# A change to a kernel

A Trainium2 kernel in raw Bass. Each change is traced through the code before it is run; then its result is given, and at the end why.

## The inputs

From the reference program:

~~~python
D_MODEL = 1024
BATCH = 1
SEQ = 512
DEPTH = 2
N_MIXERS = 2
D_FF = 2816
EPS = 1e-6
A_HEADS = 4
A_DK = 128
A_DV = 256
A_QK = A_HEADS * A_DK
A_V = A_HEADS * A_DV
A_CONV = 4
A_CHUNK = 64
A_PROJ = 2 * A_QK + 2 * A_V + 2 * A_HEADS
B_HEADS = 4
B_DH = 128
B_DV = 2 * B_DH
B_QK = B_HEADS * 2 * B_DH
B_V = B_HEADS * B_DV
B_PROJ = 2 * B_QK + B_V
ROPE_THETA = 500000.0
ROPE_DIM = B_DH // 4
Q_BLOCK = 128
N_A = (DEPTH + 1) // 2
N_B = DEPTH // 2
kernel_name = "hybrid_mlstm_diffattn_macaron_adaln"
_drawn_inputs = setup_inputs
def setup_inputs(seed: int = 0) -> dict:
    key = jax.random.key(seed)
    ks = jax.random.split(key, 24)
    f32 = jnp.float32
    def nrm(k, shape, scale):
        return jax.random.normal(k, shape, f32) * scale
    x = nrm(ks[0], (BATCH, SEQ, D_MODEL), 1.0)
    c = nrm(ks[1], (BATCH, D_MODEL), 1.0)
    offs = jax.random.randint(ks[2], (BATCH, 1), 0, 1024, dtype=jnp.int32)
    positions = (offs + jnp.arange(SEQ, dtype=jnp.int32)[None, :]).astype(jnp.int32)
    ada_w = nrm(ks[3], (DEPTH, D_MODEL, 9 * D_MODEL), 0.3 * D_MODEL ** -0.5)
    ada_base = jnp.zeros((DEPTH, 3, 3, D_MODEL), f32).at[:, :, 2, :].set(1.0)
    ada_b = (ada_base + nrm(ks[4], (DEPTH, 3, 3, D_MODEL), 0.02)).reshape(DEPTH, 9 * D_MODEL)
    norm_g = 1.0 + nrm(ks[5], (DEPTH, 3, D_MODEL), 0.02)
    ffn_w13 = nrm(ks[6], (DEPTH, 2, D_MODEL, 2 * D_FF), D_MODEL ** -0.5)
    ffn_w2 = nrm(ks[7], (DEPTH, 2, D_FF, D_MODEL), D_FF ** -0.5)
    a_w_in = nrm(ks[8], (N_A, D_MODEL, A_PROJ), D_MODEL ** -0.5)
    a_conv_w = nrm(ks[9], (N_A, A_CONV, 2 * A_QK), A_CONV ** -0.5)
    a_conv_b = nrm(ks[10], (N_A, 2 * A_QK), 0.02)
    i_bias = nrm(ks[11], (N_A, A_HEADS), 0.1)
    f_bias = jnp.linspace(3.0, 6.0, A_HEADS, dtype=f32)[None, :] + nrm(ks[12], (N_A, A_HEADS), 0.1)
    a_b_if = jnp.concatenate([i_bias, f_bias], axis=-1)
    a_norm_g = 1.0 + nrm(ks[13], (N_A, A_V), 0.02)
    a_w_out = nrm(ks[14], (N_A, A_V, D_MODEL), A_V ** -0.5)
    b_w_in = nrm(ks[15], (N_B, D_MODEL, B_PROJ), D_MODEL ** -0.5)
    b_lam = nrm(ks[16], (N_B, 4, B_DH), 0.1)
    b_norm_g = 1.0 + nrm(ks[17], (N_B, B_DV), 0.02)
    b_w_out = nrm(ks[18], (N_B, B_V, D_MODEL), B_V ** -0.5)
    final_g = 1.0 + nrm(ks[19], (D_MODEL,), 0.02)
    return {"x": x, "c": c, "positions": positions, "ada_w": ada_w, "ada_b": ada_b,
            "norm_g": norm_g, "ffn_w13": ffn_w13, "ffn_w2": ffn_w2,
            "a_w_in": a_w_in, "a_conv_w": a_conv_w, "a_conv_b": a_conv_b, "a_b_if": a_b_if,
            "a_norm_g": a_norm_g, "a_w_out": a_w_out,
            "b_w_in": b_w_in, "b_lam": b_lam, "b_norm_g": b_norm_g, "b_w_out": b_w_out,
            "final_g": final_g}
def setup_inputs(seed=0):
    import zlib
    import numpy as np
    out = dict(_drawn_inputs(seed))
    spreads = {}
    factors = {'a_conv_b': 8.0, 'a_norm_g': 12.773, 'b_norm_g': 23.937, 'final_g': 7.907}
    for name, (base, spread) in spreads.items():
        noise = np.random.default_rng([zlib.crc32(name.encode()), seed]).standard_normal(out[name].shape)
        drawn = base * np.exp(spread * noise) if base else spread * noise
        out[name] = __import__('jax').numpy.asarray(drawn.astype(out[name].dtype))
    for name, factor in factors.items():
        out[name] = (out[name] * factor).astype(out[name].dtype)
    return out
~~~

## The kernel

This version passes the check below. Parts that the changes do not touch are left out, as marked.

~~~python
import math
from contextlib import ExitStack
import numpy as np
import concourse.bass as bass
from concourse import mybir
F32 = mybir.dt.float32
F32R = mybir.dt.float32r
I32 = mybir.dt.int32
ALU = mybir.AluOpType
ACT = mybir.ActivationFunctionType
AX = mybir.AxisListType
P = 128
D = 1024
S = 512
FF = 2816
KT = D // P
FT = FF // P
ST = S // P
HEADS = 4
DK = 128
# ... lines 21 to 23 left out
LAYERS = 2
# ... lines 25 to 28 left out
LAM_INIT = 0.8 - 0.6 * math.exp(-0.3 * 1)
MASKED = -1e30
SLOTS = 4
RAWS = 2
# ... lines 33 to 39 left out
U_F0 = 0
# ... lines 41 to 65 left out
O_FFN = (O_F0, O_F1, O_F2, O_F3)
N_FFN = (0, 2, 3, 5)
SQUARES = (KT + 1, KT + 4, KT + 1, KT + 1, KT + 4, KT + 1)
# ... lines 69 to 75 stand in the diff
Q_B = Q_F2 + 2 * KT
Q_B_OUT = Q_B + 2 * KT
Q_F3 = Q_B_OUT + KT
Q_RESULT = Q_F3 + 2 * KT
Q_IN = (Q_F0, Q_A, Q_F1, Q_F2, Q_B, Q_F3, Q_RESULT)
HALVES = tuple(SQ_BASE[r] - KT * r for r in range(SUBS))
QK_TILE = tuple(8 * (r % 4 // 2) + 2 * (r // 4) + r % 2 for r in range(16))
# ... lines 83 to 85 left out
SLICES = 9 * LAYERS
EARLY = 2
ADA_FIRST = (3, 8, 13)
ADA_LOOP = 5
COLS = {}
# ... lines 91 to 93 left out
    COLS[_name] = _n
# ... lines 95 to 97 left out
def two_pi_parts(step):
    rest, parts = step * TWO_PI, []
    for _ in range(4):
        scale = 2.0 ** (10 - math.floor(math.log2(rest)))
        part = math.floor(rest * scale) / scale
# ... lines 103 to 109 stand in the diff
            return ctx.enter_context(nc.semaphore(name))
        top = [(nc.sbuf_base + 63) // 64 * 64]
        def at(name, shape, dt, offset):
            return nc.alloc_sbuf_tensor_at(name, shape, dt, offset=offset)
        def place(name, shape, dt=F32):
            offset = top[0]
            top[0] += (int(np.prod(shape[1:])) * 4 + 31) // 32 * 32
            return at(name, shape, dt, offset)
        x = place("x", [P, KT, S])
        h_hi = place("h_hi", [P, KT, S], F32R)
        h_lo = place("h_lo", [P, KT, S], F32R)
        raw = [place(f"raw{i}", [P, 1024]) for i in range(RAWS)]
        w_hi = [place(f"w_hi{i}", [P, 1024], F32R) for i in range(SLOTS)]
        w_lo = [place(f"w_lo{i}", [P, 1024], F32R) for i in range(SLOTS)]
        buf = [place(f"buf{i}", [P, S]) for i in range(2)]
        sq = place("sq", [P, S])
        sumsq = place("sumsq", [P, S])
        rstd = place("rstd", [P, S])
        ada_region = top[0]
        ada_raw = [place(f"ada_raw{i}", [P, 1024]) for i in range(2)]
        cond = place("cond", [P, D])
        region = top[0]
        g_hi = place("g_hi", [P, FT, S], F32R)
        g_lo = place("g_lo", [P, FT, S], F32R)
        region_end = top[0]
# ... lines 135 to 140 stand in the diff
        ident = place("ident", [P, P])
        mask_st = place("mask_st", [P, P])
        mask_ts = place("mask_ts", [P, P])
        select = place("select", [HEADS, HEADS, P])
        eps = place("eps", [P, 1])
        std_col = place("std_col", [P, ST])
        inv_col = place("inv_col", [P, ST])
# ... lines 148 to 153 left out
        lam_mul = place("lam_mul", [P, 2])
        lam_exp = place("lam_exp", [P, 2])
        neg_lam = place("neg_lam", [P, 1])
# ... lines 157 to 163 left out
        def carve(parts, start, end):
            made = []
            for name, shape in parts:
                made.append(at(name, shape, F32, start))
# ... lines 168 to 176 stand in the diff
        rows = at("rows", [HEADS, 8, S], F32, region + 3 * 16384)
        WT_OFF = (0, 512, 896, 1152)
        a_wt = carve([("a_wt0", [P, 1280]), ("a_wt1", [P, 1280])], ada_region, region)
        b_qk, b_v, b_o, b_at0, b_at1, b_rot, b_tmp = carve(
# ... lines 181 to 190 left out
        acc = ctx.enter_context(nc.psum_tensor("acc", [P, 4, S], F32))
        outp = ctx.enter_context(nc.psum_tensor("outp", [P, 2, S], F32))
        stat = ctx.enter_context(nc.psum_tensor("stat", [P, S], F32))
        aux = ctx.enter_context(nc.psum_tensor("aux", [P, S], F32))
        raw_loaded = [sem(f"raw_loaded{i}") for i in range(RAWS)]
        hi_ready = sem("hi_ready")
        lo_ready = sem("lo_ready")
        unit_done = sem("unit_done")
# ... lines 199 to 201 left out
        sq_done = sem("sq_done")
        sq_added = sem("sq_added")
        stat_done = sem("stat_done")
        std_ready = sem("std_ready")
        rstd_ready = sem("rstd_ready")
        rstd_spread = sem("rstd_spread")
        scale_ready = sem("scale_ready")
        gate_ready = sem("gate_ready")
        src_ready = sem("src_ready")
        act_hi_ready = sem("act_hi_ready")
# ... lines 212 to 218 stand in the diff
        ada_ready = sem("ada_ready")
        c_loaded = sem("c_loaded")
# ... lines 221 to 231 stand in the diff
        f_arg_ready = sem("f_arg_ready")
        f_log_ready = sem("f_log_ready")
# ... lines 234 to 277 left out
        def head_bank(h, d):
            return outp[:, d, :] if h == HEADS - 1 else (stat, aux)[d][:, :]
        def rstd_bank(half):
            return aux[:, 0:H2] if half == 0 else stat[:, H2:S]
        block = ctx.enter_context(nc.Block())
        @block.sync
# ... lines 284 to 290 stand in the diff
                a = (sl - EARLY) * KT + k
                if a >= 2:
                    sp.wait_ge(ada_used, a + more * KT - 1)
                sp.dma_start(ada_raw[k % 2][:, :], ada[EARLY * KT + a + more * KT])\
                  .then_inc(ada_loaded[k % 2], 16)
            def load13(p, n, more=0):
                load_unit((U_FFN[p] + n, 4 * more), w13[p * N13 + n + 4 * more])
            def ffn(p, first=0):
                U = U_FFN[p]
                def load2(m, o, more=0):
                    n, k0 = W2_SPLIT[m] * P, W2_START[m] * P
                    load_unit((U + N13 + 4 * o + m, 4 * more), w2[p * KT + o + more][:, k0:k0 + n], n)
                def step(i, more, tiles=(), slices=0):
                    each = len(tiles) // 4
                    for n in range(4):
                        load13(p, 4 * i + 4 + n, more)
                        for sl, k in tiles[n * each:(n + 1) * each]:
                            load_ada(sl, k, slices)
                for n in range(first, 4):
                    load13(p, n)
                step(0, 0, [(EARLY, k) for k in range(KT)] if p == 0 else ())
                if p < 3:
                    sl = ADA_FIRST[p]
                    with sp.Fori(0, ADA_LOOP - 1) as i:
                        step(1, 2 * i, [(sl, k) for k in range(4)], i)
                        step(2, 2 * i, [(sl, k) for k in range(4, KT)], i)
                    i = ADA_LOOP - 1
                    step(1 + 2 * i, 0, [(sl + i, k) for k in range(4)])
                    before_w2 = [(sl + i, k) for k in range(4, KT)]
                else:
                    with sp.Fori(0, ADA_LOOP - 1) as i:
                        step(1, 2 * i)
                        step(2, 2 * i)
                    step(2 * ADA_LOOP - 1, 0)
                    before_w2 = ()
                for m in range(4):
                    load2(m, 0)
# ... lines 328 to 345 stand in the diff
            load_unit((U_A + UNITS_A - 1, 0), wa[UNITS_A - 1])
            sp.wait_ge(av_done, HEADS)
            sp.dma_start(cond[:, :], c_row.broadcast_to([P, D])).then_inc(c_loaded, 16)
            ffn(1)
            ffn(2)
# ... lines 351 to 354 left out
            for half in range(2):
                for k in (0, 4):
                    sp.wait_ge(src_ready, Q_IN[SUBS] + 8 * half + k + 4)
                    sp.dma_start(out[k:k + 4, :, tok(half)].rearrange("k p s -> p k s"),
                                 x[:, k:k + 4, tok(half)]).then_inc(stored, 16)
            sp.wait_ge(stored, 16 * 4)
        @block.gpsimd
        def _(pool):
            pool.memset(ident[:, :], 0.0).then_inc(pool_step, 1)
# ... lines 364 to 366 left out
            pool.memset(ones[:, :], 1.0).then_inc(pool_consts, 1)
            pool.memset(eps[:, :], EPS).then_inc(pool_consts, 1)
            pool.wait_ge(pool_step, 4)
            pool.affine_select(out=ident[:, :], in_=ident[:, :], compare_op=ALU.not_equal, fill=1.0,
                               base=0, pattern=[[-1, P]], channel_multiplier=1).then_inc(pool_consts, 1)
            pool.affine_select(out=mask_st[:, :], in_=mask_st[:, :], compare_op=ALU.is_ge, fill=MASKED,
                               base=0, pattern=[[1, P]], channel_multiplier=-1).then_inc(pool_consts, 1)
            pool.affine_select(out=mask_ts[:, :], in_=mask_ts[:, :], compare_op=ALU.is_ge, fill=MASKED,
                               base=0, pattern=[[-1, P]], channel_multiplier=1).then_inc(pool_consts, 1)
            pool.affine_select(out=select[:, :, :], in_=select[:, :, :], compare_op=ALU.not_equal, fill=1.0,
                               base=0, pattern=[[-1, HEADS], [0, P]], channel_multiplier=1)\
                .then_inc(pool_consts, 1)
        @block.tensor
        def _(pe):
            def three(bank, a_hi, a_lo, b_hi, b_lo, start, stop):
                pe.matmul(bank, a_hi, b_hi, start=start, stop=False)
                pe.matmul(bank, a_hi, b_lo, start=False, stop=False)
                return pe.matmul(bank, a_lo, b_hi, start=False, stop=stop)
            def block_of(s, n):
                return w_hi[s][:, n * P:(n + 1) * P], w_lo[s][:, n * P:(n + 1) * P]
# ... lines 387 to 395 left out
            def first_group(U, T, n):
                for half in range(2):
                    t = tok(half)
                    for pair in range(2):
                        for k in range(KT):
                            if pair == 0:
                                pe.wait_ge(act_lo_ready, Q_IN[n] + 8 * half + k + 1)
                            for s in (2 * pair, 2 * pair + 1):
                                if half == 0 and k == 0:
                                    pe.wait_ge(lo_ready, U + s + 1)
                                    take_acc(T, s)
                                last = three(acc[:, s, t], *block_of((U + s) % SLOTS, k),
                                             h_hi[:, k, t], h_lo[:, k, t], k == 0, k == KT - 1)
                                if half == 1 and k == KT - 1:
                                    last.then_inc(unit_done, 1)
                            if half == 0 and pair == 1 and k == KT // 2 - 1:
                                spread_rstd(n, 1)
                        if half == 0 and pair == 0 and n:
                            norm_sum(n, 1)
            def out_first_group(U, T, q, before):
                for s, k in [(s, k) for k in range(KT - 2) for s in range(4)] + \
# ... lines 417 to 421 left out
                    if k == 0:
                        pe.wait_ge(lo_ready, U + s + 1)
                        take_acc(T, s)
                    last = three(acc[:, s, :], *block_of((U + s) % SLOTS, k),
                                 h_hi[:, k, :], h_lo[:, k, :], k == 0, k == KT - 1)
                    if k == KT - 1:
                        last.then_inc(unit_done, 1)
            def v_half(U, T, first):
                for m in range(4):
                    u = U + m
                    s = u % SLOTS
                    pe.wait_ge(lo_ready, u + 1)
                    for tt in range(ST):
                        if m == 0:
                            take_acc(T, first + tt)
                        for k in (2 * m, 2 * m + 1):
                            last = v_product(acc[:, tt, :], tt, k, s)
                    last.then_inc(unit_done, 1)
            def v_product(bank, tt, k, s):
                t, n = slice(tt * P, tt * P + P), k % 2 * 512
                return three(bank, h_hi[:, k, t], h_lo[:, k, t], w_hi[s][:, n:n + 512],
                             w_lo[s][:, n:n + 512], k == 0, k == KT - 1)
            def norm_sum(n, half):
                r = n - 1
                pe.wait_ge(sq_added, ADD_BASE[r] + 1 + (KT if half == 0 else SQUARES[r]))
                for j in (2 * half, 2 * half + 1):
# ... lines 448 to 467 stand in the diff
                        unit(U + 4 + k, 4 * i, acc[:, k, :])
                def out_tile(j, bank, t, use, more=0, hold=False, between=lambda m: None):
                    pe.wait_ge(out_free[bank], O_FFN[p][bank] + 1 + use + more)
                    for m in range(4):
                        base = W + 4 * j + m
                        pe.wait_ge(lo_ready, base + 1 + 8 * more)
                        pe.wait_ge(g_lo_ready, FT * p + W2_START[m] + W2_SPLIT[m])
                        for b in range(W2_SPLIT[m]):
                            kt = W2_START[m] + b
                            last = three(outp[:, bank, t], *block_of(base % SLOTS, b),
                                         g_hi[:, kt, t], g_lo[:, kt, t], kt == 0, kt == FT - 1)
                        if not hold:
                            last.then_inc(unit_done, 1)
                        elif m == 3:
                            last.then_inc(half_done, 1)
                        between(m)
                whole = slice(0, S)
                with pe.Fori(0, KT // 2 - 1) as i:
                    out_tile(0, 0, whole, 0, i)
                    out_tile(1, 1, whole, 0, i)
                out_tile(KT - 2, 0, whole, KT // 2 - 1)
                out_tile(KT - 1, 1, tok(0), KT // 2 - 1, hold=True)
                n = N_FFN[p] + 1
                def norm_first_half(m):
                    if m == 0:
                        norm_sum(n, 0)
                    if m == 1:
                        spread_rstd(n, 0)
                out_tile(KT - 1, 0, tok(1), KT // 2, between=norm_first_half)
                if p == 3:
                    norm_sum(n, 1)
                    spread_rstd(n, 1)
# ... lines 500 to 519 left out
            def mixer_a():
                U, T = U_A, T_A
# ... lines 522 to 607 left out
            def mixer_b():
                U, T = U_B, T_B
# ... lines 610 to 659 left out
                def head_sum(h):
                    pe.wait_ge(b_pair_ready, h + 1)
                    for j in range(ST):
                        last = pe.matmul(stat[:, ST * h + j:ST * h + j + 1],
# ... lines 664 to 689 left out
                    spread_inverse(2)
                    head_sum(3)
# ... lines 692 to 702 stand in the diff
            ffn(2)
            mixer_b()
            ffn(3)
# ... lines 706 to 716 stand in the diff
                    ins = act.activation(h_hi[:, k, t], buf[k % 2][:, t], ACT.Copy)
                else:
                    ins = act.activation(h_hi[:, k, t], buf[k % 2][:, t], ACT.Identity,
# ... lines 720 to 748 stand in the diff
                act.wait_ge(sq_added, ADD_BASE[r] + i + 1 + more)
                act.activation(sq[:, t], xs, ACT.Square).then_inc(sq_done, 1)
            def ffn(p):
                U, T, r = U_FFN[p], T_FFN[p], N_FFN[p]
                def step(i, more):
                    for j in range(2):
                        u, f = U + 4 * i + 2 * j, 2 * i + j
                        F = FT * p + f
                        act.wait_ge(unit_done, u + 1 + 4 * more)
# ... lines 758 to 765 left out
                        act.activation(dst, buf[j][:, :], ACT.Copy).then_inc(g_hi_ready, 1)
                        high_part(u + 5, 4 * more)
                if p == 1:
                    act.wait_ge(c_loaded, 32)
                    act.activation(cond[:, :], cond[:, :], ACT.Silu).then_inc(cond_ready, 1)
# ... lines 771 to 773 left out
                W = U + N13
# ... lines 775 to 806 left out
            def mixer_a():
                U, T = U_A, T_A
                for t in range(8):
                    high_part(U + t + 4)
# ... lines 811 to 816 stand in the diff
                act.activation(rows[:, 6, :], rows[:, 5, :], ACT.Ln, bias=1.0).then_inc(f_log_ready, 1)
                v_evac(U + 9, a_v, 0)
                v_evac(U + 13, a_v, 1)
                act.wait_ge(m_rows_ready, 1)
                act.activation(rows[:, 6, :], rows[:, 5, :], ACT.Exp, scale=-1.0).then_inc(em_row_ready, 1)
                def keep_rows(n, dst):
                    for h in range(HEADS):
                        act.wait_ge(spread_done, 4 * n + h + 1)
                        act.activation(dst[:, h, :], acc[:, h, :], ACT.Copy).then_inc(acc_free[h], 1)
                def o_gate(t):
                    act.wait_ge(unit_done, U + 17 + t + 1)
                    act.activation(a_o[:, t, :], stat[:, :], ACT.Tanh, scale=0.5).then_inc(a_o_ready, 1)
# ... lines 829 to 902 left out
            def mixer_b():
                U, T = U_B, T_B
# ... lines 905 to 976 left out
                for k in range(KT):
# ... lines 978 to 983 left out
                        head_root(3)
                    if k == 5:
# ... lines 986 to 1006 stand in the diff
            norm(4, U_B, ffn(2))
            norm(5, U_F3, mixer_b())
            between = ffn(3)
            root(SUBS, 0)
# ... lines 1011 to 1013 left out
        def _(dve):
            chain = [0]
            def link(ins):
                chain[0] += 1
                ins.then_inc(dve_step, 1)
                dve.wait_ge(dve_step, chain[0])
            def colv(name, k, n=1):
                return col[:, COLS[name] + k:COLS[name] + k + n]
# ... lines 1022 to 1028 stand in the diff
                    dve.wait_ge(act_hi_ready, q + k + 1)
                    hi = h_hi[:, k, t].bitcast(F32)
                    if bias is None:
                        ins = dve.tensor_tensor(h_lo[:, k, t], buf[k % 2][:, t], hi, ALU.subtract)
                    else:
                        ins = dve.scalar_tensor_tensor(out=h_lo[:, k, t], in0=buf[k % 2][:, t],
                                                       scalar=bias[:, k:k + 1], in1=hi,
                                                       op0=ALU.add, op1=ALU.subtract)
                    ins.then_inc(act_lo_ready, 1)
                for k in range(KT + 1):
                    if k < KT:
                        if k >= 2:
                            dve.wait_ge(act_lo_ready, q + k - 1)
# ... lines 1042 to 1046 left out
            def inverse_rms(n, half):
                two = slice(2 * half, 2 * half + 2)
                dve.wait_ge(std_ready, 2 * n + half + 1)
                link(dve.reciprocal(inv_col[:, two], std_col[:, two]))
                dve.tensor_tensor(rstd[:, tok(half)].rearrange("p (j k) -> p j k", k=P),
                                  ident[:, :].unsqueeze(1).broadcast_to([P, 2, P]),
# ... lines 1053 to 1059 stand in the diff
                def modulated(k, half):
                    if half == 0 and k in between:
                        between[k]()
                    if k == 0:
                        dve.wait_ge(rstd_spread, 2 * n + half + 1)
                    dve.scalar_tensor_tensor(out=buf[k % 2][:, tok(half)], in0=x[:, k, tok(half)],
# ... lines 1066 to 1081 stand in the diff
                dve.wait_ge(gate_ready, r + 1)
            def residual(r, i, o, bank, free, t=slice(0, S), more=0, dyn=None, unit=None):
                xs = x[:, o, t] if dyn is None else x[:, bass.ds(dyn, 1), :].rearrange("p a s -> p (a s)")
                g = gate_col[:, o:o + 1] if dyn is None else gate_col[:, bass.ds(dyn, 1)]
                dve.scalar_tensor_tensor(out=xs, in0=bank, scalar=g, in1=xs, op0=ALU.mult, op1=ALU.add)\
# ... lines 1087 to 1099 stand in the diff
                else:
                    dst = ada_v[:, bass.ds(more + sl, 1), :].rearrange("p a s -> p (a s)")
                    b = col[:, bass.ds(8 * more + COLS["ada_b"] + sl * KT, KT)]
                dve.tensor_tensor(dst, ada_sum[:, :], b, ALU.add).then_inc(ada_ready, 1)
# ... lines 1104 to 1112 stand in the diff
            def ffn(p):
                U, T, r = U_FFN[p], T_FFN[p], N_FFN[p]
                def step(i, more, tiles=(), slices=0):
                    each = len(tiles) // 4
                    for j in range(2):
# ... lines 1118 to 1122 left out
                        dve.wait_ge(unit_done, u + 2 + 4 * more)
# ... lines 1124 to 1140 left out
                with dve.Fori(0, ADA_LOOP) as i:
                    if p < 3:
                        sl = ADA_FIRST[p]
# ... lines 1144 to 1149 left out
                W = U + N13
# ... lines 1151 to 1196 left out
            def mixer_a():
                U, T = U_A, T_A
                for t in range(8):
# ... lines 1200 to 1205 left out
                    for back in range(1, TAPS):
                        ins = dve.scalar_tensor_tensor(out=y[:, back:S], in0=p[:, 0:S - back],
# ... lines 1208 to 1315 left out
                def make(t):
# ... lines 1317 to 1329 left out
                    dve.scalar_tensor_tensor(out=buf[t % 2][:, :], in0=a_o[:, t, :],
                                             scalar=ag_col[:, t:t + 1], in1=exp_m[:, h, :],
                                             op0=ALU.mult, op1=ALU.mult).then_inc(src_ready, 1)
# ... lines 1333 to 1346 left out
            def trig_arguments():
                C, Sn, A, B = b_cos[:, :], b_sin[:, :], trig_a[:, :], trig_b[:, :]
                link(dve.tensor_scalar(A, A, math.pi * (1 - 2.0 ** -22), -math.pi * (1 - 2.0 ** -22),
                                       ALU.min, ALU.max))
                dve.tensor_scalar(Sn, A, rope_row[:, 1:2], None, ALU.mult).then_inc(trig_arg, 1)
                link(dve.scalar_tensor_tensor(out=B, in0=A, scalar=-1.0, in1=A, op0=ALU.mult, op1=ALU.min))
# ... lines 1353 to 1358 stand in the diff
                chain[0] += 1
                swap = [(n + HALF) % ROPE_DIM for n in range(ROPE_DIM)]
                def rope(t):
# ... lines 1362 to 1364 left out
                    dve.tensor_tensor(b_tmp[:, :], q, b_cos[:, :], ALU.mult).then_inc(dve_step, 1)
                    chain[0] += 1
                    link(dve.tensor_tensor(b_rot[:, :], b_rot[:, :], b_sin[:, :], ALU.mult))
                    dve.tensor_tensor(q, b_tmp[:, :], b_rot[:, :], ALU.add).then_inc(rope_done, 1)
# ... lines 1369 to 1430 left out
                def make(t):
# ... lines 1432 to 1442 left out
                    dve.scalar_tensor_tensor(out=buf[t % 2][:, :], in0=b_o[:, t, :],
                                             scalar=bg_col[:, t % 2:t % 2 + 1], in1=b_qk[:, 9 + 2 * h, :],
                                             op0=ALU.mult, op1=ALU.mult).then_inc(src_ready, 1)
# ... lines 1446 to 1449 left out
            link(dve.memset(rows_one[:, :], 1.0))
            dve.wait_ge(col_loaded, 16)
# ... lines 1452 to 1478 stand in the diff
            norm(4, U_B, ffn(2))
            norm(5, U_F3, mixer_b())
            between = ffn(3)
            for half in range(2):
# ... lines 1483 to 1485 left out
                dve.wait_ge(rstd_spread, 2 * SUBS + half + 1)
                for k in range(KT):
                    dve.scalar_tensor_tensor(out=x[:, k, tok(half)], in0=x[:, k, tok(half)],
                                             scalar=colv("final_g", k), in1=rstd_bank(half),
                                             op0=ALU.mult, op1=ALU.mult).then_inc(src_ready, 1)
# ... lines 1491 to 1497 left out
def kernel(**inputs):
# ... lines 1499 to 1507 left out
    cols = np.concatenate([
# ... lines 1509 to 1512 left out
    inv_freq = (ROPE_THETA ** (-np.arange(0, ROPE_DIM, 2, dtype=np.float64) / ROPE_DIM)).astype(np.float32)
    rope_rows = np.stack([np.concatenate([inv_freq, inv_freq]),
# ... lines 1515 to 1520 stand in the diff
        "rope_rows": rope_rows,
        "positions": a["positions"],
        "ada": a["ada_w"].reshape(LAYERS, D, 9, KT, P).transpose(0, 2, 3, 4, 1).reshape(SLICES * KT, P, D),
        "w13": a["ffn_w13"].reshape(4, KT, P, 2, FT, P).transpose(0, 4, 3, 2, 1, 5).reshape(4 * N13, P, D),
        "w2": a["ffn_w2"].reshape(4, FT, P, KT, P).transpose(0, 3, 2, 1, 4).reshape(4 * KT, P, FF),
        "wa": np.concatenate([tiles(w_in[:, 0:1024]), tiles(gates), v_units(w_in[:, 1024:2048]),
                              tiles(w_in[:, 2048:3072]), tiles(a["a_w_out"][0])]),
        "wb": np.concatenate([qk[0:4], v[0:4], qk[4:16], v[4:8], tiles(a["b_w_out"][0])]),
# ... lines 1529 to 1537 left out
~~~

## The check

Each version is built for the chip and then run in the instruction-level simulator with its race detector on. The run must end, and the outputs must be finite and agree with the reference within bounds. A version can fail by a data race, a semaphore race, a deadlock, NaN or inf, wrong values, a read of memory that it has not written, or a refusal by the build. The simulator fills memory that was never written with NaN and refuses most reads of bytes that still belong to an earlier tile.

## Change 1, to the kernel above

~~~diff
--- before.py
+++ after.py
@@ -69,7 +69,7 @@
 SQ_BASE = tuple(sum(SQUARES[:r]) for r in range(SUBS))
 ADD_BASE = tuple(SQ_BASE[r] + r for r in range(SUBS))
 Q_F0 = 0
-Q_A = Q_F0 + 2 * KT
+Q_A = Q_F0 + KT
 Q_A_OUT = Q_A + 2 * KT
 Q_F1 = Q_A_OUT + KT
 Q_F2 = Q_F1 + 2 * KT
@@ -103,7 +103,7 @@
         parts.append(part)
         rest -= part
     return parts
-def build_trunk(nc, xT, c_row, cols, gate_bias, rope_rows, positions, ada, w13, w2, wa, wb, out):
+def build_trunk(nc, xT, x_rows, c_row, cols, gate_bias, rope_rows, positions, ada, w13, w2, wa, wb, out):
     ctx = ExitStack()
     with ctx:
         def sem(name):
@@ -135,6 +135,8 @@
         col = place("col", [P, N_COLS])
         ada_v = place("ada_v", [P, SLICES, KT])
         ada_sum = place("ada_sum", [P, KT])
+        early_sum = place("early_sum", [P, EARLY, KT])
+        tok_sum = place("tok_sum", [P, ST])
         scale_col = place("scale_col", [P, KT])
         gate_col = place("gate_col", [P, KT])
         ones = place("ones", [P, P])
@@ -168,9 +170,10 @@
                 start += int(np.prod(shape[1:])) * 4
             assert start <= end, (parts, start - end)
             return made
-        early_ada, x_sq = carve(
-            [("early_ada", [P, EARLY * KT, 1024]), ("x_sq", [P, KT, S])],
+        early_ada, x_tok, raw2, raw3 = carve(
+            [("early_ada", [P, KT, EARLY, 1024]), ("x_tok", [P, ST, D]), ("raw2", [P, 1024]), ("raw3", [P, 1024])],
             region, region_end)
+        early_raw = (raw2, raw3)
         a_qk, a_v, a_o, a_h, neg_m, exp_m = carve(
             [("a_qk", [P, 8, S]), ("a_v", [P, ST, 1024]), ("a_o", [P, 8, S]), ("a_h", [P, 8, S]),
              ("neg_m", [P, HEADS, S]), ("exp_m", [P, HEADS, S])], region, region_end)
@@ -212,7 +215,12 @@
         act_lo_ready = sem("act_lo_ready")
         g_hi_ready = sem("g_hi_ready")
         g_lo_ready = sem("g_lo_ready")
-        early_loaded = [sem(f"early_loaded{i}") for i in range(EARLY * KT // 2)]
+        early_loaded = [sem(f"early_loaded{k}") for k in range(KT)]
+        early_raw_loaded = [sem(f"early_raw_loaded{i}") for i in range(2)]
+        early_bias = sem("early_bias")
+        early_ready = sem("early_ready")
+        x_tok_loaded = [sem(f"x_tok_loaded{i}") for i in range(2)]
+        x_tok_summed = sem("x_tok_summed")
         ada_loaded = [sem(f"ada_loaded{i}") for i in range(2)]
         ada_used = sem("ada_used")
         early_used = sem("early_used")
@@ -221,11 +229,12 @@
         col_loaded = sem("col_loaded")
         small_loaded = sem("small_loaded")
         pos_loaded = sem("pos_loaded")
-        x_loaded = sem("x_loaded")
+        x_loaded = [sem(f"x_loaded{i}") for i in range(2)]
         cond_ready = sem("cond_ready")
         pool_consts = sem("pool_consts")
         lam_mul_ready = sem("lam_mul_ready")
         lam_sum_done = sem("lam_sum_done")
+        lam_sum_kept = sem("lam_sum_kept")
         lam_exp_ready = sem("lam_exp_ready")
         lam_ready = sem("lam_ready")
         a_qk_ready = sem("a_qk_ready")
@@ -284,7 +293,12 @@
         def _(sp):
             def load_unit(u, src, n=1024):
                 base, more = u
-                if base >= RAWS:
+                if 2 <= base < 4:
+                    sp.dma_start(early_raw[base - 2][:, :], src).then_inc(early_raw_loaded[base - 2], 16)
+                    return
+                if base in (4, 5):
+                    sp.wait_ge(lo_ready, base - 4 + 1)
+                elif base > 5:
                     sp.wait_ge(lo_ready, base + more - RAWS + 1)
                 sp.dma_start(raw[base % RAWS][:, 0:n], src).then_inc(raw_loaded[base % RAWS], 16)
             def load_ada(sl, k, more=0):
@@ -328,18 +342,34 @@
                     for sl, k in before_w2[m:m + 1]:
                         load_ada(sl, k)
                 if p == 2:
-                    sp.wait_ge(ada_ready, SLICES)
+                    sp.wait_ge(ada_ready, SLICES - EARLY)
                     sp.dma_start(pos_i[:, :], positions.broadcast_to([ROPE_DIM, S])).then_inc(pos_loaded, 16)
                 with sp.Fori(0, KT - 1) as o:
                     for m in range(4):
                         load2(m, 1, o)
-            for c in range(EARLY * KT // 2):
-                if c == KT // 2:
-                    load13(0, 0)
-                    load13(0, 1)
-                sp.dma_start(early_ada[:, 2 * c:2 * c + 2, :],
-                             ada[2 * c:2 * c + 2].rearrange("u p n -> p u n")).then_inc(early_loaded[c], 16)
-            ffn(0, 2)
+            def load_early(k):
+                sp.dma_start(early_ada[:, k, :, :], ada[k:k + KT + 1:KT].rearrange("u p n -> p u n"))\
+                  .then_inc(early_loaded[k], 16)
+            def load_x(i):
+                sp.dma_start(x[:, 4 * i:4 * i + 4, :], xT[:, 4 * i:4 * i + 4, :]).then_inc(x_loaded[i], 16)
+            sp.dma_start(col[:, :], cols).then_inc(col_loaded, 16)
+            load_early(0)
+            for i in range(2):
+                sp.dma_start(x_tok[:, 2 * i:2 * i + 2, :], x_rows[:, 2 * i:2 * i + 2, :])\
+                  .then_inc(x_tok_loaded[i], 16)
+            load_early(1)
+            load_x(0)
+            load13(0, 0)
+            load13(0, 1)
+            load_early(2)
+            load_early(3)
+            load13(0, 2)
+            load13(0, 3)
+            load_early(4)
+            load_x(1)
+            for k in range(5, KT):
+                load_early(k)
+            ffn(0, 4)
             with sp.Fori(0, (UNITS_A - 1) // 4) as i:
                 for k in range(4):
                     load_unit((U_A + k, 4 * i), wa[4 * i + k])
@@ -448,20 +478,31 @@
                     last = pe.matmul(stat[:, j:j + 1], sumsq[:, j * P:(j + 1) * P], ones[:, 0:1],
                                      start=True, stop=True)
                 last.then_inc(stat_done, 1)
-            def first_norm_sum(half):
-                pe.wait_ge(sq_done, KT)
-                for j in (2 * half, 2 * half + 1):
-                    for k in range(KT):
-                        last = pe.matmul(stat[:, j:j + 1], x_sq[:, k, j * P:(j + 1) * P], ones[:, 0:1],
-                                         start=k == 0, stop=k == KT - 1)
-                last.then_inc(stat_done, 1)
             def spread_rstd(n, half):
                 pe.wait_ge(rstd_ready, 2 * n + half + 1)
                 pe.matmul(rstd_bank(half), ones[:, :], rstd[:, tok(half)], start=True, stop=True)\
                   .then_inc(rstd_spread, 1)
+            def opening_group():
+                def product(s, k):
+                    if k == 0:
+                        pe.wait_ge(lo_ready, s + 1)
+                    pe.wait_ge(act_lo_ready, k + 1)
+                    last = three(acc[:, s, :], *block_of(s, k), h_hi[:, k, :], h_lo[:, k, :], k == 0, k == KT - 1)
+                    if k == KT - 1:
+                        last.then_inc(unit_done, 1)
+                for pair in range(2):
+                    for k in range(2):
+                        for s in (2 * pair, 2 * pair + 1):
+                            product(s, k)
+                for k in range(2, KT):
+                    for s in range(4):
+                        product(s, k)
             def ffn(p):
                 U, T, W = U_FFN[p], T_FFN[p], U_FFN[p] + N13
-                first_group(U, T, N_FFN[p])
+                if p == 0:
+                    opening_group()
+                else:
+                    first_group(U, T, N_FFN[p])
                 with pe.Fori(0, FT // 2 - 1) as i:
                     for k in range(4):
                         pe.wait_ge(acc_free[k], T[k] + 1 + i)
@@ -692,11 +733,9 @@
                 out_projection(U + 24, T_B_OUT, O_B_OUT, Q_B_OUT, 5, {2: before_two, 4: lambda: spread_inverse(3)})
             pe.wait_ge(pool_consts, 6)
             pe.wait_ge(lam_mul_ready, 1)
-            pe.matmul(aux[:, 0:2], ones[:, :], lam_mul[:, :], start=True, stop=True).then_inc(lam_sum_done, 1)
-            pe.wait_ge(lam_exp_ready, 1)
-            first_norm_sum(0)
-            first_norm_sum(1)
-            spread_rstd(0, 0)
+            pe.matmul(stat[:, 0:2], ones[:, :], lam_mul[:, :], start=True, stop=True).then_inc(lam_sum_done, 1)
+            pe.wait_ge(rstd_ready, 2)
+            pe.matmul(aux[:, :], ones[:, :], rstd[:, :], start=True, stop=True).then_inc(rstd_spread, 2)
             ffn(0)
             mixer_a()
             ffn(1)
@@ -706,11 +745,15 @@
         @block.scalar
         def _(act):
             def high_part(base, more=0, n=1024):
-                act.wait_ge(raw_loaded[base % RAWS], 16 * (base // RAWS + 1) + (16 // RAWS) * more)
-                if base >= SLOTS:
+                if 2 <= base < 4:
+                    act.wait_ge(early_raw_loaded[base - 2], 16)
+                elif base < 2:
+                    act.wait_ge(raw_loaded[base], 16)
+                else:
+                    act.wait_ge(raw_loaded[base % RAWS], 16 * (base // RAWS) + (16 // RAWS) * more)
                     act.wait_ge(unit_done, base + more - SLOTS + 1)
-                act.activation(w_hi[base % SLOTS][:, 0:n], raw[base % RAWS][:, 0:n], ACT.Copy)\
-                   .then_inc(hi_ready, 1)
+                src = early_raw[base - 2] if 2 <= base < 4 else raw[base % RAWS]
+                act.activation(w_hi[base % SLOTS][:, 0:n], src[:, 0:n], ACT.Copy).then_inc(hi_ready, 1)
             def split_high(q, k, t=slice(0, S), bias=None):
                 act.wait_ge(src_ready, q + 1)
                 if bias is None:
@@ -720,29 +763,22 @@
                                          bias=bias[:, k:k + 1])
                 ins.then_inc(act_hi_ready, 1)
             def root(n, half):
-                act.wait_ge(stat_done, 2 * n + half + 1 if n else 2)
+                act.wait_ge(stat_done, 2 * (n - 1) + half + 1)
                 act.activation(std_col[:, 2 * half:2 * half + 2], stat[:, 2 * half:2 * half + 2], ACT.Sqrt,
                                bias=eps[:, 0:1], scale=1.0 / D).then_inc(std_ready, 1)
             def norm(n, U, between):
-                if n == 0:
-                    high_part(U)
-                    high_part(U + 1)
                 root(n, 0)
-                if n == 0:
-                    root(n, 1)
-                else:
-                    high_part(U)
-                act.wait_ge(ada_ready, 3 * n + 1)
+                high_part(U)
+                act.wait_ge(ada_ready, 3 * n + 1 - EARLY)
                 for k in range(KT):
                     if k in between:
                         between[k]()
-                    if k == 0 and n:
+                    if k == 0:
                         high_part(U + 1)
                     split_high(Q_IN[n] + k, k, tok(0), ada_v[:, 3 * n, :])
                     if k in (4, 6):
                         high_part(U + k // 2)
-                if n:
-                    root(n, 1)
+                root(n, 1)
                 for k in range(KT):
                     split_high(Q_IN[n] + KT + k, k, tok(1), ada_v[:, 3 * n, :])
             def square(r, i, xs, t=slice(0, S), more=0):
@@ -811,6 +847,8 @@
                     read_out(act, T, t)
                     act.activation(a_qk[:, t, :], buf[t % 2][:, :], ACT.Silu).then_inc(a_qk_ready, 1)
                 high_part(U + 12)
+                act.wait_ge(lam_sum_kept, 1)
+                act.activation(lam_exp[:, :], lam_exp[:, :], ACT.Exp).then_inc(lam_exp_ready, 1)
                 act.wait_ge(f_arg_ready, 1)
                 act.activation(rows[:, 5, :], rows[:, 3, :], ACT.Exp).then_inc(act_step, 1)
                 act.wait_ge(act_step, 1)
@@ -986,21 +1024,37 @@
                         keep_factor(3)
                 return out_projection(U + 24, T_B_OUT, O_B_OUT, 4)
             act.dma_start(cond[:, :], c_row.broadcast_to([P, D])).then_inc(c_loaded, 16)
-            act.dma_start(col[:, :], cols).then_inc(col_loaded, 16)
-            act.dma_start(x[:, :, :], xT).then_inc(x_loaded, 16)
             act.dma_start(gbias[:, :], gate_bias).then_inc(small_loaded, 16)
             act.dma_start(rope_row[:, :], rope_rows).then_inc(small_loaded, 16)
-            act.wait_ge(col_loaded, 16)
+            act.preload_act_table(ACT.Silu)
             act.wait_ge(c_loaded, 16)
             act.activation(cond[:, :], cond[:, :], ACT.Silu).then_inc(cond_ready, 1)
-            act.wait_ge(lam_sum_done, 1)
-            act.activation(lam_exp[:, :], aux[:, 0:2], ACT.Exp).then_inc(lam_exp_ready, 1)
             act.preload_act_table(ACT.Sqrt)
-            act.wait_ge(x_loaded, 16)
+            act.wait_ge(pool_consts, 6)
+            for j in range(ST):
+                act.wait_ge(x_tok_loaded[j // 2], 16)
+                act.activation(x_tok[:, j, :], x_tok[:, j, :], ACT.Square, accum_out=tok_sum[:, j:j + 1])\
+                   .then_inc(x_tok_summed, 1)
+            act.wait_ge(x_tok_summed, ST)
+            act.activation(std_col[:, :], tok_sum[:, :], ACT.Sqrt, bias=eps[:, 0:1], scale=1.0 / D)\
+               .then_inc(std_ready, 2)
+            def early_columns(k):
+                act.wait_ge(early_used, EARLY * (k + 1))
+                act.activation(ada_v[:, 0, k:k + 1], early_sum[:, 0, k:k + 1], ACT.Identity,
+                               bias=col[:, COLS["ada_b"] + k:COLS["ada_b"] + k + 1]).then_inc(early_ready, 1)
+                act.activation(scale_col[:, k:k + 1], early_sum[:, 1, k:k + 1], ACT.Identity,
+                               scale=col[:, COLS["norm_g"] + k:COLS["norm_g"] + k + 1],
+                               bias=gate_col[:, k:k + 1]).then_inc(early_ready, 1)
+            act.wait_ge(col_loaded, 16)
+            act.wait_ge(early_bias, 1)
+            early_columns(0)
             for k in range(KT):
-                act.activation(x_sq[:, k, :], x[:, k, :], ACT.Square).then_inc(sq_done, 1)
-            act.wait_ge(pool_consts, 6)
-            norm(0, U_F0, {})
+                if k < 4:
+                    high_part(k)
+                if k + 1 < KT:
+                    early_columns(k + 1)
+                act.wait_ge(early_ready, EARLY * (k + 1))
+                split_high(Q_F0 + k, k, slice(0, S), ada_v[:, 0, :])
             norm(1, U_A, ffn(0))
             norm(2, U_F1, mixer_a())
             norm(3, U_F2, ffn(1))
@@ -1022,7 +1076,8 @@
             def low_part(base, more=0, n=1024):
                 dve.wait_ge(hi_ready, base + more + 1)
                 s = base % SLOTS
-                dve.tensor_tensor(w_lo[s][:, 0:n], raw[base % RAWS][:, 0:n],
+                src = early_raw[base - 2] if 2 <= base < 4 else raw[base % RAWS]
+                dve.tensor_tensor(w_lo[s][:, 0:n], src[:, 0:n],
                                   w_hi[s][:, 0:n].bitcast(F32), ALU.subtract).then_inc(lo_ready, 1)
             def lows(q, bias, make, t=slice(0, S), units=None):
                 def low(k):
@@ -1053,7 +1108,7 @@
                                   inv_col[:, two].unsqueeze(2).broadcast_to([P, 2, P]), ALU.mult)\
                    .then_inc(rstd_ready, 1)
             def norm(n, U, between):
-                dve.wait_ge(ada_ready, 3 * n + 2)
+                dve.wait_ge(ada_ready, 3 * n + 2 - EARLY)
                 dve.scalar_tensor_tensor(out=scale_col[:, :], in0=ada_v[:, 3 * n + 1, :], scalar=1.0,
                                          in1=colv("norm_g", n * KT, KT), op0=ALU.add, op1=ALU.mult)\
                    .then_inc(scale_ready, 1)
@@ -1066,16 +1121,14 @@
                                              scalar=scale_col[:, k:k + 1], in1=rstd_bank(half),
                                              op0=ALU.mult, op1=ALU.mult).then_inc(src_ready, 1)
                 for half in range(2):
-                    if n or half:
-                        inverse_rms(n, half)
+                    inverse_rms(n, half)
                     if half == 0:
-                        if n:
-                            low_part(U)
-                        dve.wait_ge(scale_ready, n + 1)
-                    units = None if half else {4: U + 2, 6: U + 3} if n == 0 else {0: U + 1, 4: U + 2, 6: U + 3}
+                        low_part(U)
+                        dve.wait_ge(scale_ready, n)
+                    units = None if half else {0: U + 1, 4: U + 2, 6: U + 3}
                     lows(Q_IN[n] + KT * half, ada_v[:, 3 * n, :], lambda k: modulated(k, half), tok(half), units)
             def prepare_residual(r, factor):
-                dve.wait_ge(ada_ready, 3 * r + 3)
+                dve.wait_ge(ada_ready, 3 * r + 3 - EARLY)
                 dve.tensor_scalar(gate_col[:, :], ada_v[:, 3 * r + 2, :], factor, None, ALU.mult)\
                    .then_inc(gate_ready, 1)
                 dve.memset(sumsq[:, :], 0.0).then_inc(sq_added, 1)
@@ -1087,13 +1140,12 @@
                    .then_inc(free, 1)
                 if unit is not None:
                     low_part(*unit)
-                dve.wait_ge(sq_done, KT + SQ_BASE[r] + i + 1 + more)
+                dve.wait_ge(sq_done, SQ_BASE[r] + i + 1 + more)
                 dve.wait_ge(sq_added, ADD_BASE[r] + i + 1 + more)
                 dve.tensor_tensor(sumsq[:, t], sumsq[:, t], sq[:, t], ALU.add).then_inc(sq_added, 1)
-            def ada_tile(src, t, done):
+            def ada_tile(src, total, done):
                 dve.tensor_tensor_reduce(out=src, in0=src, in1=cond[:, :], scale=1.0, scalar=0.0,
-                                         op0=ALU.mult, op1=ALU.add, accum_out=ada_sum[:, t:t + 1])\
-                   .then_inc(done, 1)
+                                         op0=ALU.mult, op1=ALU.add, accum_out=total).then_inc(done, 1)
             def ada_bias(sl, more=0):
                 if isinstance(more, int):
                     dst, b = ada_v[:, sl, :], colv("ada_b", sl * KT, KT)
@@ -1104,9 +1156,9 @@
             def ada_one(sl, k, more=0):
                 a = (sl - EARLY) * KT + k
                 dve.wait_ge(ada_loaded[k % 2], 16 * (a // 2 + 1) + 64 * more)
-                if k == 0:
-                    dve.wait_ge(ada_ready, sl + more)
-                ada_tile(ada_raw[k % 2][:, :], k, ada_used)
+                if k == 0 and sl > EARLY:
+                    dve.wait_ge(ada_ready, sl - EARLY + more)
+                ada_tile(ada_raw[k % 2][:, :], ada_sum[:, k:k + 1], ada_used)
                 if k == KT - 1:
                     dve.wait_ge(ada_used, (sl - EARLY + 1) * KT + 8 * more)
                     ada_bias(sl, more)
@@ -1353,6 +1405,9 @@
                 dve.tensor_scalar(C, B, math.pi / 2, None, ALU.add).then_inc(trig_arg, 1)
             def mixer_b():
                 U, T = U_B, T_B
+                dve.wait_ge(lam_exp_ready, 1)
+                link(dve.tensor_tensor(neg_lam[:, :], lam_exp[:, 1:2], lam_exp[:, 0:1], ALU.subtract))
+                dve.tensor_scalar(neg_lam[:, :], neg_lam[:, :], LAM_INIT, None, ALU.subtract).then_inc(lam_ready, 1)
                 dve.wait_ge(trig_ready, 2)
                 dve.tensor_scalar(bg_col[:, :], colv("b_norm_g", 0, 2), 1.0 - LAM_INIT, None, ALU.mult)\
                    .then_inc(dve_step, 1)
@@ -1452,27 +1507,46 @@
             lam = COLS["lam"]
             dve.tensor_tensor(lam_mul[:, :], col[:, lam:lam + 3:2], col[:, lam + 1:lam + 4:2], ALU.mult)\
                .then_inc(lam_mul_ready, 1)
-            dve.wait_ge(lam_exp_ready, 1)
-            link(dve.tensor_tensor(neg_lam[:, :], lam_exp[:, 1:2], lam_exp[:, 0:1], ALU.subtract))
-            dve.tensor_scalar(neg_lam[:, :], neg_lam[:, :], LAM_INIT, None, ALU.subtract).then_inc(lam_ready, 1)
+            dve.scalar_tensor_tensor(out=gate_col[:, :], in0=colv("ada_b", KT, KT), scalar=1.0,
+                                     in1=colv("norm_g", 0, KT), op0=ALU.add, op1=ALU.mult).then_inc(early_bias, 1)
             dve.wait_ge(cond_ready, 1)
-            for sl in range(EARLY):
-                for k in range(KT):
-                    n = sl * KT + k
-                    if n % 2 == 0:
-                        dve.wait_ge(early_loaded[n // 2], 16)
-                    if k == 0 and sl:
-                        dve.wait_ge(ada_ready, sl)
-                    ada_tile(early_ada[:, n, :], k, early_used)
-                    if n == EARLY * KT - 3:
-                        dve.wait_ge(pool_consts, 6)
-                        inverse_rms(0, 0)
-                dve.wait_ge(early_used, (sl + 1) * KT)
-                ada_bias(sl)
-                if sl == 0:
-                    low_part(U_F0)
-                    low_part(U_F0 + 1)
-            norm(0, U_F0, {})
+            def early_modulated(k):
+                dve.wait_ge(early_ready, EARLY * (k + 1))
+                if k == 0:
+                    dve.wait_ge(rstd_spread, 2)
+                dve.wait_ge(x_loaded[k // 4], 16)
+                if k >= 2:
+                    dve.wait_ge(act_lo_ready, k - 1)
+                dve.scalar_tensor_tensor(out=buf[k % 2][:, :], in0=x[:, k, :], scalar=scale_col[:, k:k + 1],
+                                         in1=aux[:, :], op0=ALU.mult, op1=ALU.mult).then_inc(src_ready, 1)
+            def early_low(k):
+                dve.wait_ge(act_hi_ready, k + 1)
+                dve.scalar_tensor_tensor(out=h_lo[:, k, :], in0=buf[k % 2][:, :], scalar=ada_v[:, 0, k:k + 1],
+                                         in1=h_hi[:, k, :].bitcast(F32), op0=ALU.add, op1=ALU.subtract)\
+                   .then_inc(act_lo_ready, 1)
+            for k in range(KT + 1):
+                if k < KT:
+                    dve.wait_ge(early_loaded[k], 16)
+                    for sl in range(EARLY):
+                        ada_tile(early_ada[:, k, sl, :], early_sum[:, sl, k:k + 1], early_used)
+                if k == 1:
+                    dve.wait_ge(pool_consts, 6)
+                    dve.wait_ge(std_ready, 2)
+                    link(dve.reciprocal(inv_col[:, :], std_col[:, :]))
+                    dve.tensor_tensor(rstd[:, :].rearrange("p (j k) -> p j k", k=P),
+                                      ident[:, :].unsqueeze(1).broadcast_to([P, ST, P]),
+                                      inv_col[:, :].unsqueeze(2).broadcast_to([P, ST, P]), ALU.mult)\
+                       .then_inc(rstd_ready, 2)
+                    low_part(0)
+                    low_part(1)
+                if k >= 1:
+                    early_modulated(k - 1)
+                if k in (3, 4):
+                    low_part(k - 1)
+                if k >= 1:
+                    early_low(k - 1)
+            dve.wait_ge(lam_sum_done, 1)
+            dve.tensor_copy(lam_exp[:, :], stat[:, 0:2]).then_inc(lam_sum_kept, 1)
             norm(1, U_A, ffn(0))
             norm(2, U_F1, mixer_a())
             norm(3, U_F2, ffn(1))
@@ -1515,6 +1589,7 @@
                           np.repeat(np.array([-1.0, 1.0], np.float32), HALF)], axis=1)
     arrays = {
         "xT": a["x"][0].T.reshape(KT, P, S).transpose(1, 0, 2),
+        "x_rows": a["x"][0].reshape(ST, P, D).transpose(1, 0, 2),
         "c_row": a["c"],
         "cols": cols,
         "gate_bias": a["a_b_if"][0].reshape(2, HEADS).T,
~~~

### Trace

1. Hunks in order.
   - `Q_A` becomes `Q_F0 + KT`, moving src/act counts.
   - `build_trunk` takes `x_rows`.
   - `early_sum` and `tok_sum` are placed. `early_ada`, `x_tok`, `raw2` and `raw3` are carved from the region.
   - New or changed semaphore lines: `early_loaded[8]`, `early_raw_loaded[2]`, `early_bias`, `early_ready`, `x_tok_loaded[2]`, `x_tok_summed`, `x_loaded[2]`, `lam_sum_kept`.
   - sync: `load_unit` gets cases for bases 2 to 5, the SLICES wait drops by EARLY, and the opening loads are reordered.
   - PE: `first_norm_sum` goes, `opening_group` comes, the lam sum moves to `stat`, and one full-width spread goes into `aux`.
   - Act: `high_part` counts, `root`, `norm`, the lam Exp moved into `mixer_a`, token squares, `early_columns`, and a new opening loop.
   - DVE: `low_part` source, the `ada_ready`, `scale_ready` and `sq_done` counts, `ada_tile` target, `neg_lam` moved, and a new opening loop.
   - Host: the `x_rows` array.

2. Counts. The opening makes 8 increments of `src_ready`, `act_hi_ready` and `act_lo_ready`, so `Q_A` = 8 agrees. `ada_ready` no longer counts slices 0 and 1. Norm 1 waits 3+1-2 = 2 for slice 3, where slices 2 and 3 give 2. `prepare_residual(0)` waits 1, given by slice 2. `scale_ready` first rises in norm 1, and its wait is n = 1. `stat_done` loses its two opening increments, and `root(1, 0)` waits 1. The `sq_done` wait drops the same KT as the removed squares. All of these agree.

3. Carve size: `early_ada` 8·2·4096 = 65536, `x_tok` 16384, `raw2` and `raw3` 8192, sum 90112. The region is 2·22·2048 = 90112. It fits exactly, so the assert holds. The placed growth is about 96 bytes. The total cannot be formed because placements are left out.

4. Could `g_hi`/`g_lo` overwrite live opening data? Act waits `early_used` 16 in `early_columns(7)`, which covers the DVE reads of `early_ada`. DVE waits `std_ready` 2, issued after `act.wait_ge(x_tok_summed, ST)`, so the token squares are finished. `raw2` and `raw3` are read by Act before `hi_ready`, and DVE waits on `hi_ready`. The overlap is ordered.

5. Raw slots. Slot 0 holds units 0, 4, 6; `high_part(4)` waits 16·2 = 32, which is the second load. Slot 1 holds 1, 5, 7; unit 5 also waits 32. `load_unit` for 4 waits `lo_ready` 1, for 5 waits 2, for 6 waits 5. Units 2 and 3 have their own buffers and semaphores. No slot is overwritten early.

6. The early loads. `ada[k:k + KT + 1:KT]` gives k and k+8, for k = 7 the tiles 7 and 15, matching slices 0 and 1. In `early_columns(k)` the shift is sum + ada_b, and the scale is sum·g + (b+1)·g with `gate_col` holding the second term. The algebra matches the former `(ada+1)*g`. Token j·128+p lands in `std_col[p, j]`, the layout that the diagonal `rstd` needs.

7. Can the new Act and DVE opening loops run against each other? Start with Act. After the squares it increments `std_ready` by 2, waits `col_loaded` and `early_bias` (DVE gives it before its `cond_ready` wait), and runs `early_columns(0)`, which waits `early_used` 2. DVE at k = 0 runs two tiles and gives 2. Act at k = 0 runs `high_part(0)`, so `hi_ready` = 1. It then runs `early_columns(1)`, which waits `early_used` 4.

8. DVE at k = 1 runs two more tiles, so `early_used` = 4, and Act finishes `early_columns(1)` with `early_ready` = 4. Act then reaches `split_high(Q_F0 + k, ...)` with k = 0, whose first line is `act.wait_ge(src_ready, q + 1)`, a wait for `src_ready` 1. Act is held there with `hi_ready` = 1, because `high_part(1)` belongs to its k = 1 trip.

9. DVE is still in its k = 1 trip. The `std_ready` wait for 2 is met, the reciprocal and `rstd` run. Then comes `low_part(0)`, waiting `hi_ready` 1: met. Next is `low_part(1)`, whose line is `dve.wait_ge(hi_ready, base + more + 1)`, a wait for `hi_ready` 2. Only `high_part` increments `hi_ready` in the printed code, and Act has issued it once.

10. Could anything else raise `src_ready` to 1? In the opening its producer is `early_modulated(0)`, under `if k >= 1: early_modulated(k - 1)`, which stands after `low_part(1)` in the same DVE trip. The later producers (mixer `make`, `norm`, the final output loop) follow in DVE program order too. Could anything else raise `hi_ready` to 2? The Act prelude before the loop has `early_columns(0)` and no `high_part`; the removed `norm(0)` did `high_part(U)` and `high_part(U + 1)` together before any split. Both engines run in program order, so the cycle is: Act waits `src_ready` 1, held by DVE behind `low_part(1)`; DVE waits `hi_ready` 2, held by Act behind `split_high(0)`.

11. PE meanwhile. The lam sum into `stat` runs, the spread into `aux` runs after `rstd_ready` 2, then `product(0, 0)` passes `lo_ready` 1 and stops on `act_lo_ready` 1. Sync stops at unit 4 or later. Unit 4 can load (`lo_ready` 1), while unit 5 needs `lo_ready` 2. Neither engine can break the cycle.

12. Remaining places. The DVE copy of `stat[:, 0:2]` is behind `lam_sum_done`, and PE reuses `stat` only after later DVE counts. `lam_exp` goes copy, Exp, subtract through `lam_sum_kept` and `lam_exp_ready`. Three compute instructions of the change increment by 2, whereas the Trainium skill's overview names 1 for compute semaphores; whether the builder objects is not shown, and this leaves a small chance of refusal.

13. Weighing: the cycle of steps 8 to 10 depends on no timing and occurs on every schedule, in the first trips of the opening. No race or wrong value was found ahead of it. The forecast is that the run stops with Act on `src_ready` and DVE on `hi_ready`.

Verdict before the run: it deadlocks (chance of passing: 3 in 100).

### Result

The version deadlocked.

~~~text
DeadlockException: Deadlock detected!
simulate(): machine quiescent with 16 timeline(s) still parked — deadlock:
  Core 0: DVE waits for ACT, ACT waits for DVE.
  The program has branches, so an instruction said to be still to come may never run.
  Core 0: DVE is stuck at I-8498 (TensorTensor, kernel.py:1080): hi_ready (Sem102) is 1 and must be >= 2. ACT I-6777 (Activation, kernel.py:756) would add 1, but comes 1 instruction after I-6775, where ACT is stuck; 159 more instructions would add to it.
  Core 0: ACT is stuck a
~~~

## Trying a fix

Step 10 found this cycle: `hi_ready` is 1 of 2 for DVE's `low_part(1)`, and ACT's adder I-6777 stands behind stuck I-6775. The ACT line is cut. `low_part(1)` must follow `early_modulated(0)`; the existing `k in (3, 4)` slot extends naturally to unit 1.

~~~diff
--- before.py
+++ after.py
@@ -1539,8 +1539,7 @@
                        .then_inc(rstd_ready, 2)
                     low_part(0)
-                    low_part(1)
                 if k >= 1:
                     early_modulated(k - 1)
-                if k in (3, 4):
+                if k in (2, 3, 4):
                     low_part(k - 1)
                 if k >= 1:
~~~

DVE now makes `src_ready` 1 before it needs `hi_ready` 2, so Act passes `split_high` for k = 0 and reaches `high_part(1)`. At k = 2, `low_part(1)` follows `early_modulated(1)`; units 2 and 3 keep their places. The order and total of `lo_ready` stay 0, 1, 2, 3, so no count moves and no space is added. PE and sync only wait longer for unit 1. A race or wrong value behind the deadlock remains the main risk. Chance of passing: 82 in 100.

The patched version passed the check.

The run confirms that the deadlock is gone in the simulator; the patched version was not run on a chip. The patch cures the fault. It gives up `low_part(1)` in trip k = 1, so unit 1 and the load of unit 5 wait for trip k = 2. "`low_part(1)` must follow `early_modulated(0)`" holds only with Act's order kept: moving `high_part(1)` before the first `split_high` is another place to mend.

## Why change 1 failed

The Trainium skill's PSUM page says that the ScalarE and VectorE queues are strict FIFO. So two increments are never made when each stands, on its own engine, behind a wait for the other. Before the change, Act's `norm(0)` issued `high_part(U)` and `high_part(U + 1)` together ahead of any split, and that protected DVE's paired low parts. The Trainium skill's page "Debugging Trainium Hangs" names unsatisfiable semaphore waits as a cause of hangs, so a chip would be expected to hang too (not run).

The trace in hindsight. The forecast was right, and steps 8 to 10 decided it.

Recounted: the carve is 65536 + 16384 + 8192 = 90112 bytes against 2·22·2048 = 90112, and units 4 and 5 wait for `lo_ready` 1 and 2.

Step 12's doubt about a builder refusal of increments by 2 is settled for this check: the program was built and simulated, and the patched version passes with them on `std_ready`, `rstd_ready` and `rstd_spread`. That settles nothing about the chip. Step 3 left the total SBUF sum open because of left-out placements. The build and the passing patched version settle it.

To carry over. When a paired prelude is folded into per-trip loops on two engines, write out both queues for the first two trips and check that no awaited increment stands behind a wait whose own increment stands behind the first wait on the other engine. Here one engine consumed two units in a trip while the other had produced one.
